# Decoder block: attention and mLSTM mixer, then a seven-product gated feed-forward

A Trainium2 kernel in Tile, and a series of changes to it. Each change is traced through the code, then its result is given.

The kernel runs four blocks of 512 tokens through a mixer (softmax attention and an mLSTM branch, then `residual_out`, which writes `x1`) and then a gated feed-forward over two halves of 1024 tokens, with each product formed as seven half-size products. Most matmul operands are split into a high and a low float32r part and multiplied three times into PSUM. Side work such as `hprep`, `h_combine` and `ada_stream` runs as generators that `tick` steps by an estimated clock `now[0]`, so the clock decides where their instructions stand in the code order. Tile derives the waits from that code order, and slots come from shared tags such as `big` (9), `raw` (2), `split` (4) and `ob` (5). `run2` loads weights and prepares parts a few places ahead of the part whose matmuls are being issued.

## The kernel

This version passes the check below. Parts that the changes do not touch are left out, as marked.

~~~python
import math
from contextlib import ExitStack
import numpy as np
import concourse.bass as bass
import concourse.tile as tile
from concourse import mybir
from concourse.masks import make_identity
F32 = mybir.dt.float32
F32R = mybir.dt.float32r
I32 = mybir.dt.int32
U32 = mybir.dt.uint32
AF = mybir.ActivationFunctionType
ALU = mybir.AluOpType
AX = mybir.AxisListType
PSUM = bass.MemoryType.PSUM
P = 128
S = 2048
D = 1024
KD = D // P
TB = 512
NT = TB // P
NBLK = S // TB
FF = 2816
NFF = FF // P
T2 = 1024
NP = NFF // 2
HQ, HKV, HD = 8, 2, 64
GQ = HQ // HKV
MH, MD = 4, 128
EPS = 1e-6
NEG = -1.0e30
L_X, L_HT = 16000.0, 1400.0
L_ROPE, L_ROPEK, L_QK, L_ATT2 = 5000.0, 2100.0, 1500.0, 3500.0
L_GATE, L_SCAN = 1800.0, 3000.0
L_SOFT, L_PT, L_PV = 8000.0, 1300.0, 1000.0
L_ML, L_KW, L_OUT, L_STATE = 3200.0, 2600.0, 1500.0, 1500.0
L_S, L_LN = 1800.0, 5000.0
ADA = [(0, 256, (0,)), (256, 256, ()), (512, 256, ()), (768, 256, ())]
ADA_AHEAD = (1, 3, 4)
C_Q, C_K, C_QM, C_KM, C_VM, C_OM, C_IF, C_GA, C_GM = 0, 512, 768, 1280, 1792, 2304, 2816, 2824, 3848
PI = math.pi
# ... lines 42 to 53 left out
def decoder_block(ctx: ExitStack, tc: tile.TileContext, a: dict, out: bass.AP, dbg=None):
    nc = tc.nc
    V, A, G, T = nc.vector, nc.scalar, nc.gpsimd, nc.tensor
# ... lines 57 to 59 left out
    const = ctx.enter_context(tc.tile_pool(name="const", bufs=1))
    const.tile([P, 8], F32, name="const_end")
    small = ctx.enter_context(tc.tile_pool(name="small", bufs=2))
    small.tile([P, 8], F32, name="small_end", bufs=1)
    wpool = ctx.enter_context(tc.tile_pool(name="wpool", bufs=2))
    hpool = ctx.enter_context(tc.tile_pool(name="hpool", bufs=1))
    bpool = ctx.enter_context(tc.tile_pool(name="bpool", bufs=9))
    ps_acc = ctx.enter_context(tc.tile_pool(name="ps_acc", bufs=4, space=PSUM))
    ps_mix = ctx.enter_context(tc.tile_pool(name="ps_mix", bufs=4, space=PSUM))
    mpool = p1.enter_context(tc.tile_pool(name="mpool", bufs=1))
    tpool = p1.enter_context(tc.tile_pool(name="tpool", bufs=1))
    opool = ctx.enter_context(tc.tile_pool(name="opool", bufs=1, side="right"))
    kvp = p1k.enter_context(tc.tile_pool(name="kvp", bufs=1, side="right"))
    uid = [0]
    def nm(s):
        uid[0] += 1
        return f"{s}{uid[0]}"
    def acc_tile():
        return ps_acc.tile([P, 512], F32, tag="acc", name=nm("acc"))
    def mix_tile():
        return ps_mix.tile([P, 512], F32, tag="mix", name=nm("mix"))
    def tx(shape, dtype=F32):
        return tpool.tile(shape, dtype, tag="tx", name=nm("tx"), bufs=6)
    def tm(shape, dtype=F32):
        return mpool.tile(shape, dtype, tag="tm", name=nm("tm"), bufs=9)
    def big(shape, dtype=F32):
        t = bpool.tile([P, 2048], dtype, tag="big", name=nm("big"))
        return t.rearrange("p (k c) -> p k c", k=shape[0])
    w_ada = a["w_ada"][0]
    def load_x(src, big, i):
        xb = big([2, D])
        nc.sync.dma_start(xb, src[i * 256:(i + 1) * 256, :].rearrange("(t p) c -> p t c", p=P))
# ... lines 92 to 119 left out
    c_sb = const.tile([P, KD], F32, name="c_sb")
    nc.sync.dma_start(c_sb, a["c"].rearrange("o (p k) -> (o p) k", k=KD))
    b_if = const.tile([P, 8], F32, name="b_if")
    nc.sync.dma_start(b_if, a["b_if"].to_broadcast([P, 8]))
    sinks = const.tile([P, HQ], F32, name="sinks")
    nc.sync.dma_start(sinks, a["attn_sinks"].to_broadcast([P, HQ]))
    ada_raws = {c0: load_ada(c0, n) for c0, n, _ in ADA[:ADA_AHEAD[0]]}
    ident = const.tile([P, P], F32, name="ident")
    make_identity(nc, ident)
    ones = const.tile([P, P], F32, name="ones")
    V.memset(ones, 1.0)
    m_prev = const.tile([P, P], F32, name="m_prev")
    G.affine_select(out=m_prev, in_=ones, pattern=[[1, P]], compare_op=ALU.is_gt, fill=0.0, base=0, channel_multiplier=-1)
    mt_cur = const.tile([P, P], F32, name="mt_cur")
    G.affine_select(out=mt_cur, in_=ones, pattern=[[1, P]], compare_op=ALU.is_ge, fill=0.0, base=0, channel_multiplier=-1)
    mt_prev = const.tile([P, P], F32, name="mt_prev")
    V.tensor_scalar(mt_prev, mt_cur, -1.0, 1.0, op0=ALU.mult, op1=ALU.add)
    cneg = const.tile([P, P], F32, name="cneg")
    V.tensor_scalar(cneg, mt_prev, NEG, None, op0=ALU.mult)
    negc = const.tile([P, P], F32, name="negc")
    G.memset(negc, NEG)
    nhalf = const.tile([P, 4], F32, name="nhalf")
    G.memset(nhalf, -0.5)
    half_pi = const.tile([P, 1], F32, name="half_pi")
    G.memset(half_pi, PI / 2)
    inv_freq = const.tile([P, HD // 2], F32, name="inv_freq")
# ... lines 146 to 148 left out
    cols = const.tile([P, P], F32, name="cols")
# ... lines 150 to 158 left out
    pos = const.tile([P, S // P], F32, name="pos")
# ... lines 160 to 162 left out
    def mm(o, lhsT, rhs, start, stop, resumed=False):
        n = int(np.prod(rhs.shape[1:]))
        now[0] += max(110.0, n * 0.422) if rhs.dtype == F32R else max(218.0, n * 1.7)
        T.matmul(o, lhsT=lhsT, rhs=rhs, start=start, stop=stop, skip_group_check=resumed)
    def transpose(o, i):
        now[0] += 110.0
        k = i.shape[0]
        T.transpose(o, i, ident[:k, :k])
    def spawn(gen, delay=0.0):
        st = [now[0] + delay, gen, False, False]
        streams.append(st)
        return st
    def step(st):
# ... lines 176 to 179 left out
        except StopIteration:
            st[2] = True
            streams.remove(st)
    def tick(banks=True):
        while True:
            due = [st for st in streams if st[0] <= now[0] and (banks or not st[3])]
            if not due:
                return
            step(min(due, key=lambda st: st[0]))
    def finish(sts):
        for st in sts:
            while not st[2]:
                now[0] = max(now[0], min(q[0] for q in streams))
                tick()
    RAWC = KD * 264
    def raw_tile(shape):
        n = int(np.prod(shape))
        t = wpool.tile([P, RAWC], F32, tag="raw", name=nm("raw"))
        return t[:, :n].rearrange("p (k c) -> p k c", k=shape[0])
    def split_tile(name):
        return wpool.tile([P, 1024], F32R, tag="split", name=nm(name), bufs=4)
    def split(src, shape, pair_heads=False, eng=V):
        n = int(np.prod(shape))
        hi, lo = split_tile("whi"), split_tile("wlo")
# ... lines 204 to 215 left out
    class Raw:
        def __init__(self, load):
            self.load, self.tile, self.left = load, None, 0
    class Piece:
        def __init__(self, raw, view, shape, mms, pair_heads=False):
            self.raw, self.view, self.shape, self.mms, self.pair_heads = raw, view, shape, mms, pair_heads
            self.wt = None
            raw.left += 1
    def mm3(ps, l, r, first, last):
        mm(ps, l[0], r[0], first, False)
        mm(ps, l[0], r[1], False, False)
        mm(ps, l[1], r[0], False, last)
    def raw_cols(w, nk, c0, n):
        def load():
            t = raw_tile([nk, n])
            nc.sync.dma_start(t, w[:, c0:c0 + n].rearrange("(k p) c -> p k c", p=P))
            return t
        return Raw(load)
    def raw_rows(w, k0, nk, c0):
        def load():
            t = raw_tile([nk, 512])
            nc.sync.dma_start(t, w[k0 * P:(k0 + nk) * P, c0:c0 + 512].rearrange("(k p) c -> p k c", p=P))
            return t
        return Raw(load)
    def feature_tile(raw, view, k, i, rhs, evac):
        def mms(wt):
            ps = acc_tile()
            for kk in range(k):
                mm3(ps, (wt[0][:, kk, :], wt[1][:, kk, :]), rhs(kk), kk == 0, kk == k - 1)
                yield
            evac(i, ps)
        return Piece(raw, view, [k, P], mms)
    def feature_tiles(w, k, c0, n, rhs, evac):
        for i0 in range(0, n, 2):
            raw = raw_cols(w, k, c0 + i0 * P, 2 * P)
            for j in range(2):
                yield feature_tile(raw, lambda t, j=j: t[:, :, j * P:(j + 1) * P], k, i0 + j, rhs, evac)
    def token_group(srcs, nk, n, lhs, evac, pair_heads=False, stagger=1):
        acc = []
        srcs = list(srcs)
        held = []
        def make(si, k0, kc):
            def mms(wt):
                if not acc:
                    acc.extend(acc_tile() for _ in range(NT))
                held.append((wt, k0, kc))
                if len(srcs) - stagger <= si < len(srcs) - 1:
                    return
                for t in range(NT):
                    for w_, k0_, kc_ in held:
                        for j in range(kc_):
                            kk = k0_ + j
                            mm3(acc[t][:, :n], lhs(kk, t), (w_[0][:, j, :], w_[1][:, j, :]), kk == 0, kk == nk - 1)
                            yield
                    if si == len(srcs) - 1:
                        evac(t, acc[t])
                held.clear()
            return mms
# ... lines 274 to 316 left out
    s1 = const.tile([P, KD], F32, name="s1")
    s2 = const.tile([P, KD], F32, name="s2")
    b1 = const.tile([P, 48], F32, name="b1")
    V.tensor_scalar(b1, cols[:, off["b_ada"]:off["b_ada"] + 48], 1.0, None, op0=ALU.add)
    sh1 = const.tile([P, KD], F32, name="sh1")
    sh2 = const.tile([P, KD], F32, name="sh2")
    gg_m = mpool.tile([P, D], F32, name="gg_m")
# ... lines 324 to 349 left out
    def ada_terms(acc, raw, k0, kn):
        for k in range(kn):
# ... lines 352 to 354 left out
            else:
                V.scalar_tensor_tensor(acc, raw[:, k, :], c_, acc, op0=ALU.mult, op1=ALU.add)
    def ada_first(c0, n, raws, on_pe):
        t0, nt = c0 // P, n // P
        acc = [tm([P, n]) for _ in range(2)]
# ... lines 360 to 376 left out
    def ada_stream(parts, gap):
        for part, kind in parts:
            for ch in range(4):
                c0 = part * D + ch * 256
                acc = small.tile([P, 256], F32, tag="acc_ada", name=nm("acc_ada"), bufs=1)
                for k0 in range(0, KD, 2):
                    raw = tx([P, 2, 256])
                    nc.sync.dma_start(raw, w_ada[:, c0:c0 + 256].rearrange("(p k) c -> p k c", k=KD)[:, k0:k0 + 2, :])
                    ada_terms(acc, raw, k0, 2)
                    yield gap
                if kind == "gate":
                    br = tx([1, 256])
                    nc.sync.dma_start(br, a["b_ada"][:, c0:c0 + 256])
                    V.tensor_tensor(acc[0:1, :], acc[0:1, :], br, op=ALU.add)
                    yield gap
                ada_tail(acc, part, ch, kind)
                yield gap
    def rsqrt_of_sumsq(ss, n, r=None):
        ms = small.tile([P, 4], F32, tag="ms", name=nm("ms"), bufs=4)
        V.tensor_scalar(ms[:, :n], ss, 1.0 / D, EPS, op0=ALU.mult, op1=ALU.add)
        if r is None:
            r = small.tile([P, 4], F32, tag="rs", name=nm("rs"), bufs=6)
        G.tensor_tensor(r[:, :n], ms[:, :n], nhalf[:, :n], op=ALU.pow)
        return r
    H = {}
    def hprep(key, src, big, s_c, sh_c, first=False):
        hi = hpool.tile([P, KD, TB], F32R, tag="hhi", name=nm("hhi"))
        lo = hpool.tile([P, KD, TB], F32R, tag="hlo", name=nm("hlo"))
        H[key] = hi, lo
        xs = []
        xbs = x_first if first else [load_x(src, big, i) for i in range(2)]
        for i in range(2):
            xb = xbs[i]
            ss = small.tile([P, 4], F32, tag="ss", name=nm("ss"), bufs=4)
            for t in range(2):
                for hf in range(2):
                    junk = tx([P, 512])
                    A.activation(junk, xb[:, t, hf * 512:(hf + 1) * 512], AF.Square, accum_out=ss[:, 2 * hf + t:2 * hf + t + 1])
            V.tensor_tensor(ss[:, 0:2], ss[:, 0:2], ss[:, 2:4], op=ALU.add)
            r = rsqrt_of_sumsq(ss[:, 0:2], 2)
            for t in range(2):
                if first:
                    A.activation(xb[:, t, :], xb[:, t, :], AF.Copy, scale=r[:, t:t + 1])
                else:
                    V.tensor_scalar(xb[:, t, :], xb[:, t, :], r[:, t:t + 1], None, op0=ALU.mult)
                xs.append(xb[:, t, :])
        yield L_X
        for k in range(KD):
            ps = mix_tile()
            for t in range(NT):
                transpose(ps[:, t * P:(t + 1) * P], xs[t][:, k * P:(k + 1) * P])
            A.activation(hi[:, k, :], ps, AF.Identity, scale=s_c[:, k:k + 1], bias=sh_c[:, k:k + 1])
            v = tx([P, 512])
            A.activation(v, ps, AF.Identity, scale=s_c[:, k:k + 1], bias=sh_c[:, k:k + 1])
            (G if first else V).tensor_tensor(lo[:, k, :], v, hi[:, k, :].bitcast(F32), op=ALU.subtract)
            yield L_HT
    rx = const.tile([P, S // P], F32, name="rx")
    def residual_out(nk, lhs, w, keep, resid, gg, dst, t0, late=None):
        st = {}
        def evac(hf, t, ps):
            if not st:
                st["ss"] = small.tile([P, 8], F32, tag="ss8", name=nm("ss8"), bufs=2)
                st["keep"] = keep([NT, 512])
            ss = st["ss"]
            junk = tx([P, 512])
            A.activation(junk, ps, AF.Square, accum_out=ss[:, hf * 4 + t:hf * 4 + t + 1])
            if late is not None and hf and not t:
                st["keep2"] = keep([NT, 512])
            y = st["keep"][:, t, :] if hf == 0 else tx([P, 512]) if late is None else st["keep2"][:, t, :]
            V.tensor_tensor(y, ps, gg[:, hf * 512:(hf + 1) * 512], op=ALU.mult)
            if hf == 0:
                return
            rest = norm_and_add(t, y)
            if late is None:
                for _ in rest:
                    pass
            else:
                late.append(rest)
        def norm_and_add(t, y):
            ss = st["ss"]
            s = small.tile([P, 1], F32, tag="ss1", name=nm("ss1"), bufs=4)
            V.tensor_tensor(s, ss[:, t:t + 1], ss[:, 4 + t:5 + t], op=ALU.add)
            r = rsqrt_of_sumsq(s, 1)
            sx = small.tile([P, 2], F32, tag="sx", name=nm("sx"), bufs=4)
            for h2 in range(2):
                c = slice(h2 * 512, (h2 + 1) * 512)
                xr = resid(t, c)
                yield 4000.0
                y0 = y if h2 else st["keep"][:, t, :]
                if h2:
                    V.scalar_tensor_tensor(xr, y0, r[:, 0:1], xr, op0=ALU.mult, op1=ALU.add)
                else:
                    A.activation(y0, y0, AF.Copy, scale=r[:, 0:1])
                    G.tensor_tensor(xr, y0, xr, op=ALU.add)
                nc.sync.dma_start(dst[t * P:(t + 1) * P, c], xr)
                yield 2000.0
                A.activation(y0, xr, AF.Square, accum_out=sx[:, h2:h2 + 1])
            V.tensor_tensor(sx[:, 0:1], sx[:, 0:1], sx[:, 1:2], op=ALU.add)
            rsqrt_of_sumsq(sx[:, 0:1], 1, rx[:, t0 + t:t0 + t + 1])
        for hf in range(2):
            yield from token_group(srcs_rows(w, nk, hf * 512), nk, 512, lhs, lambda t, ps, hf=hf: evac(hf, t, ps))
    def load_rows(src):
        def rows(t, c):
            xr = unit() if "pool" in F else tx([P, 512])
            nc.sync.dma_start(xr, src[t * P:(t + 1) * P, c])
            return xr
        return rows
    x1 = [tc.dram_tile([TB, D], F32, name=f"x1_{b}") for b in range(NBLK)]
    def rope_tables(b):
        def t_():
            return tx([P, NT, 32])
        y, t1, t2, fr = t_(), t_(), t_(), t_()
        V.tensor_tensor(y, inv_freq.unsqueeze(1).to_broadcast([P, NT, 32]),
                        pos[:, b * NT:(b + 1) * NT].unsqueeze(2).to_broadcast([P, NT, 32]), op=ALU.mult)
        MAG = 1.5 * 2.0 ** 23
        def rnd(dst, src, step, scale=None):
            if scale is None:
                V.tensor_scalar(dst, src, MAG * step, None, op0=ALU.add)
            else:
                V.tensor_scalar(dst, src, scale, MAG * step, op0=ALU.mult, op1=ALU.add)
            V.tensor_scalar(dst, dst, -MAG * step, None, op0=ALU.add)
        first = True
        for e in (20, 8):
            rnd(t1, y, 2.0 ** e)
            V.tensor_tensor(y, y, t1, op=ALU.subtract)
            turns = (2.0 ** e) / (2.0 * PI)
            f = turns - round(turns)
            fa = round(f * 4096.0) / 4096.0
            fb = round((f - fa) * 2.0 ** 24) / 2.0 ** 24
            fc = f - fa - fb
            sc = 2.0 ** -e
            rnd(t2, t1, 1.0, scale=fa * sc)
            V.scalar_tensor_tensor(t2, t1, fa * sc, t2, op0=ALU.mult, op1=ALU.subtract)
            if first:
                V.tensor_copy(fr, t2)
            else:
                V.tensor_tensor(fr, fr, t2, op=ALU.add)
            V.scalar_tensor_tensor(fr, t1, fb * sc, fr, op0=ALU.mult, op1=ALU.add)
            V.scalar_tensor_tensor(fr, t1, fc * sc, fr, op0=ALU.mult, op1=ALU.add)
            first = False
        rnd(t1, fr, 1.0)
        V.tensor_tensor(fr, fr, t1, op=ALU.subtract)
        p1, p2, p3 = _parts(2.0 * PI, (12, 12, None))
        def reduce_(z):
            rnd(t1, z, 1.0, scale=1.0 / (2.0 * PI))
            for p_ in (p1, p2, p3):
                V.scalar_tensor_tensor(z, t1, -p_, z, op0=ALU.mult, op1=ALU.add)
        reduce_(y)
        V.scalar_tensor_tensor(y, fr, 2.0 * PI, y, op0=ALU.mult, op1=ALU.add)
        reduce_(y)
        lim = float(np.nextafter(np.float32(PI), np.float32(0)))
        V.tensor_scalar(y, y, -lim, lim, op0=ALU.max, op1=ALU.min)
        V.scalar_tensor_tensor(t2, y, -1.0, y, op0=ALU.mult, op1=ALU.min)
        sin = small.tile([P, NT, 32], F32, tag="sin", name=nm("sin"), bufs=1)
        cos = small.tile([P, NT, 32], F32, tag="cos", name=nm("cos"), bufs=1)
        A.activation(sin, y, AF.Sin)
        A.activation(cos, t2, AF.Sin, bias=half_pi[:, 0:1])
        return sin, cos
    kth = kvp.tile([P, P + TB], F32R, name="kth")
    ktl = kvp.tile([P, P + TB], F32R, name="ktl")
    vat = kvp.tile([P, NT + 1, P], F32, name="vat")
    vmt = kvp.tile([P, NT, MH, MD + 1], F32, name="vmt")
    for t in range(NT):
        V.memset(vmt[:, t, :, MD:MD + 1], 1.0)
    hist = kvp.tile([P, 8, 3], F32, name="hist")
    V.memset(hist, 0.0)
    gt = kvp.tile([P, NT, 36], F32, name="gt")
    V.memset(gt, 0.0)
    rw = kvp.tile([68, TB], F32, name="rw")
    V.memset(rw, 0.0)
    mrow = kvp.tile([MH, TB + 1], F32, name="mrow")
    V.memset(mrow, 0.0)
    kvp.tile([P, 48], F32, name="kvp_end")
    C = {}
    def c_tile(n):
        C[n] = kvp.tile([P, MH, MD + 1], F32, tag="cst", name=nm("cst"), bufs=3)
# ... lines 553 to 562 left out
    def block(b):
        R = {}
        def lhs_h(kk, t):
            return tuple(p_[:, kk, t * P:(t + 1) * P] for p_ in H[b])
        def rhs_h(kk):
            return tuple(p_[:, kk, :] for p_ in H[b])
# ... lines 569 to 572 left out
        def rope(ps, heads, t):
            sin, cos = tables[b]
            W = heads * HD
# ... lines 576 to 590 left out
        def q_stream(t, y):
# ... lines 592 to 598 left out
            A.activation(hi, pv, AF.Copy, scale=HD ** -0.5)
            V.scalar_tensor_tensor(qtl[:, :, t * P:(t + 1) * P], pv, HD ** -0.5, hi.bitcast(F32), op0=ALU.mult, op1=ALU.subtract)
        R["qk"] = []
        def evac_q(t, ps):
            R["qk"].append(spawn(q_stream(t, rope(ps, HQ, t))))
        yield from token_group(srcs_rows(w_in, KD, C_Q), KD, 512, lhs_h, evac_q, pair_heads=True)
        def carry():
            if b > 0:
                V.tensor_copy(kth[:, :P], kth[:, TB:TB + P].bitcast(F32))
                V.tensor_copy(ktl[:, :P], ktl[:, TB:TB + P].bitcast(F32))
                V.tensor_copy(vat[:, 0, :], vat[:, NT, :])
        yield carry
        if b == 2:
            yield lambda: F.update(hc=spawn(h_combine(0, STAGED, 8500.0)))
        def load_kv():
            raw = raw_tile([KD, 264])
            nc.sync.dma_start(raw[:, :, :256], w_in[:, C_K:C_K + 256].rearrange("(k p) c -> p k c", p=P))
            nc.sync.dma_start(raw[:, :, 256:], w_in[:, C_IF:C_IF + 8].rearrange("(k p) c -> p k c", p=P))
            return raw
        def k_stream(t, y):
            yield L_ROPEK
            pt = mix_tile()
            transpose(pt[:, :P], y)
            hi = kth[:, (t + 1) * P:(t + 2) * P]
            A.copy(hi, pt[:, :P])
            V.tensor_tensor(ktl[:, (t + 1) * P:(t + 2) * P], pt[:, :P], hi.bitcast(F32), op=ALU.subtract)
        def evac_kv(t, ps):
# ... lines 626 to 631 left out
        def gates():
            fv = gt[:, :, 32:36]
            e_, u_, d_, l_, n_ = [small.tile([P, NT, 4], F32, tag=f"sp{i}", name=nm("sp"), bufs=1) for i in range(5)]
# ... lines 635 to 662 left out
            sm = small.tile([MH, 8], F32, tag="sm", name=nm("sm"), bufs=1)
# ... lines 664 to 669 left out
            mp = small.tile([P, MH, 8], F32, tag="mp", name=nm("mp"), bufs=1)
# ... lines 671 to 675 left out
            cl = small.tile([P, NT, 3, 4], F32, tag="cl", name=nm("cl"), bufs=1)
# ... lines 677 to 679 left out
            ex = small.tile([P, 3, NT, MH], F32, tag="ex", name=nm("ex"), bufs=1)
# ... lines 681 to 686 left out
        def attention(t):
# ... lines 688 to 693 left out
            mx = small.tile([P, HQ], F32, tag="mx", name=nm("mx"))
            nm_ = small.tile([P, HQ], F32, tag="nmx", name=nm("nmx"))
            sums = small.tile([P, HQ], F32, tag="sums", name=nm("sums"))
            es = small.tile([P, HQ], F32, tag="es", name=nm("es"))
# ... lines 698 to 723 left out
            for g in range(2):
# ... lines 725 to 729 left out
                V.reciprocal(sums[:, hs], sums[:, hs])
                G.tensor_tensor(sc[g], sc[g], sums[:, hs].unsqueeze(2).to_broadcast([P, GQ, P]), op=ALU.mult)
            yield L_SOFT
            pcs, pps = [], []
            for g in range(2):
                pt = mix_tile()
                for j in range(GQ):
                    transpose(pt[:, j * P:(j + 1) * P], sc[g][:, j, :])
                pc = tm([P, GQ, P])
                ptv = pt.rearrange("p (j q) -> p j q", j=GQ)
                V.tensor_tensor(pc, ptv, mt_cur.unsqueeze(1).to_broadcast([P, GQ, P]), op=ALU.mult)
                pcs.append(pc)
                if not first:
                    pp = tm([P, GQ, P])
                    V.tensor_tensor(pp, ptv, mt_prev.unsqueeze(1).to_broadcast([P, GQ, P]), op=ALU.mult)
                    pps.append(pp)
                yield L_PT if g == 0 else L_PV
            yps = mix_tile()
            for src_, tt, st_, sp_ in ((pcs, t + 1, True, first), (pps, t, False, True)):
                for g, p_ in enumerate(src_):
                    mm(yps[g * 64:(g + 1) * 64, :], vat[:, tt, g * 64:(g + 1) * 64], p_.rearrange("p j q -> p (j q)"), st_, sp_)
            now[0] -= 1500.0
            yv = yps.rearrange("p (j q) -> p j q", j=GQ)
            A.copy(yah[:, :, qs], yv)
            V.tensor_tensor(yal[:, :, qs], yv, yah[:, :, qs].bitcast(F32), op=ALU.subtract)
        def attention_pair(ts):
            for t in ts:
                yield from attention(t)
                yield 500.0
        def stage2():
            finish(R["qk"])
            R["att"] = [spawn(attention_pair((0, 2)), L_QK), spawn(attention_pair((1, 3)), L_QK + L_ATT2)]
            R["gs"] = [spawn(gates(), L_QK)]
# ... lines 763 to 825 left out
        def chunk_out(c):
# ... lines 827 to 837 left out
            den = small.tile([P, MH], F32, tag="den", name=nm("den"))
            st = small.tile([P, MH, 6], F32, tag="st", name=nm("st"))
            mv = small.tile([P, MH, 2], F32, tag="mv", name=nm("mv"))
            vr = small.tile([P, MH], F32, tag="vr", name=nm("vr"))
# ... lines 842 to 859 left out
            cf = small.tile([P, MH], F32, tag="cf", name=nm("cf"))
# ... lines 861 to 886 left out
        def branch_tiles(w, perm, rhs, evac):
            for i0 in range(0, KD, 4):
                def load(i0=i0):
                    raw = raw_tile([4, 512])
                    if perm:
                        for g in range(2):
                            nc.sync.dma_start(raw[g * 64:(g + 1) * 64],
                                              w[g * 256:(g + 1) * 256, i0 * P:i0 * P + 512].rearrange("(j d) c -> d j c", d=64))
                    else:
                        nc.sync.dma_start(raw, w[:, i0 * P:i0 * P + 512].rearrange("(k p) c -> p k c", p=P))
                    return raw
                raw = Raw(load)
                for i2 in range(0, 4, 2):
                    def mms(wt, i=i0 + i2):
                        hi, lo = rhs()
                        for j in range(2):
                            ps = acc_tile()
                            for kk in range(4):
                                mm3(ps, tuple(p_[:, kk, j * P:(j + 1) * P] for p_ in wt), (hi[:, kk, :], lo[:, kk, :]), kk == 0, kk == 3)
                                yield
                            evac(i + j, ps)
# ... lines 908 to 927 left out
        def evac_m(i, ps):
# ... lines 929 to 932 left out
            A.copy(hi, g_)
            G.tensor_tensor(lo, g_, hi.bitcast(F32), op=ALU.subtract)
        yield from branch_tiles(w_bm, False, lambda: (R["ymh"], R["yml"]), evac_m)
        def stage6():
            if b == 0:
                finish(R["ada_m"])
                R_ada.append(spawn(ada_stream([(4, "scale"), (3, "shift")], 9000.0)))
            if b == 1:
                finish(R_ada)
                R_ada.append(spawn(ada_stream([(5, "gate")], 12000.0)))
            if b + 1 < NBLK:
                R["hp"] = spawn(hprep(b + 1, x_d[(b + 1) * TB:(b + 2) * TB, :], big, s1, sh1))
                tables[b + 1] = rope_tables(b + 1)
        yield stage6
        if b + 1 == NBLK:
            yield lambda: [fetch(n_, i_) for n_, i_ in (("T4", 1), ("T1", 0), ("T1", 1))]
        last = list(residual_out(KD, lambda kk, t: tuple(R[m, kk // 4][:, kk % 4, t * P:(t + 1) * P] for m in ("mh", "ml")),
                                 a["w_out"][0], big, load_rows(x_d[b * TB:(b + 1) * TB, :]), gg_m, x1[b], b * NT,
                                 F["rest"] if b + 1 == NBLK else None))
        yield from last[:-1]
        if b + 1 == NBLK:
            yield lambda: F["ahead"](2)
        yield last[-1]
        if b + 1 < NBLK:
            yield lambda: finish([R["hp"]])
    R_ada = []
    PROD = (("11", "11"), ("12", "21"), ("S2", "T2"), ("22", "T4"), ("S1", "T1"), ("S3", "T3"), ("S4", "22"))
    IN_X = (0, 2, 4, 6)
    wg, wu, wdn = a["w_ffn_gate"][0], a["w_ffn_up"][0], a["w_ffn_down"][0]
    NB2 = S // T2
    HC = {}
    F = {"rest": []}
    as_d = [tc.dram_tile([P, 7, NP, TB], F32, name=f"as_d{i}") for i in range(NB2)]
    ws_d = tc.dram_tile([P, 4, NP, TB], F32, name="ws_d")
    def unit():
        return F["pool"].tile([P, TB], F32, tag="w", name=nm("w"), bufs=16)
    def quad(t):
        return t.rearrange("p (k c) -> p k c", k=4)
    def split_unit(src, hi=None, lo=None):
        if hi is None:
            t = split_tile("hl")
            hi, lo = t[:, :TB], t[:, TB:]
        v = (lambda t: quad(t)) if len(src.shape) == 3 else (lambda t: t)
        A.copy(v(hi), src)
        V.tensor_tensor(v(lo), src, v(hi).bitcast(F32), op=ALU.subtract)
        return hi, lo
    class Part:
        def __init__(self, raw, prep, mms, weave=False):
            self.raw, self.prep, self.mms, self.weave = raw, prep, mms, weave
            self.before = lambda: None
            raw.left += 1
    def run2(items):
        items = list(items)
        parts = [p for p in items if isinstance(p, Part)]
        raws = []
        for p in parts:
            if p.raw not in raws:
                raws.append(p.raw)
        nload = nprep = done = 0
        made = {}
        def advance(most=len(parts)):
            nonlocal nload, nprep
            while True:
                alive = sum(1 for r in raws[max(0, nload - 3):nload] if r.left)
                if nload < len(raws) and alive < 2:
                    raws[nload].tile = raws[nload].load()
                    nload += 1
                    continue
                if nprep < most and nprep < done + parts[nprep].ahead and parts[nprep].raw.tile is not None:
                    p = parts[nprep]
                    made[nprep] = p.prep()
                    p.raw.left -= 1
                    nprep += 1
                    continue
                return
# ... lines 1008 to 1018 left out
    NAMES = ("11", "21", "T2", "T4", "T1", "T3", "22")
    def open_hc():
        p1k.close()
        hcp = ctx.enter_context(tc.tile_pool(name="hcp", bufs=1, side="right", reuse_waits="tile"))
        for name, tag in (("11", "hhi"), ("21", "hlo")):
            t = hpool.tile([P, KD, TB], F32R, tag=tag, name=f"hc{name}")
            HC[name] = t[:, :4, :], t[:, 4:, :]
        t2h, t2l, t4h = [hcp.tile([P, 4, TB], F32R, name=f"hc{x}") for x in ("T2h", "T2l", "T4h")]
        hcp.tile([P, 8], F32, name="hc_end")
# ... lines 1028 to 1035 left out
    def ob():
        return opool.tile([P, TB], F32, tag="ob", name=nm("ob"), bufs=5)
    def fetch(name, i):
        nc.sync.dma_start(hc_part(name, i).bitcast(F32), hc_d[:, NAMES.index(name), i])
    STAGED, PLACED = True, False
    def h_combine(b2, staged, gap):
        def put(name, k, v):
            if staged:
                t = opool.tile([P, 2, TB], F32R, tag="os", name=nm("os"), bufs=1)
                split_unit(v, t[:, 0, :], t[:, 1, :])
                nc.sync.dma_start(hc_d[:, NAMES.index(name), :, k, :], t.bitcast(F32))
            else:
                split_unit(v, hc_part(name, 0)[:, k, :], hc_part(name, 1)[:, k, :])
                F["put"].add((name, k))
        def load(k, half, i):
            t = ob()
            c0 = (k + 4 * half) * P
            x_ = t.rearrange("p (t c) -> p t c", t=4)
            nc.sync.dma_start(x_, x1[b2 * 2 + i][:, c0:c0 + P].rearrange("(t p) c -> p t c", p=P))
            return x_
        def scaled(x_, i):
            t0 = b2 * 8 + i * 4
            V.tensor_tensor(x_, x_, rx[:, t0:t0 + 4].unsqueeze(2).to_broadcast([P, 4, P]), op=ALU.mult)
        def turned(x_, k, half):
            kk = k + 4 * half
            ps = mix_tile()
# ... lines 1062 to 1066 left out
        QUADS = ((0, 0), (0, 1), (1, 0), (1, 1))
# ... lines 1068 to 1070 left out
        for k in range(4):
# ... lines 1072 to 1090 left out
            put("T2", k, t2)
            yield gap
            put("T4", k, q.pop("21"))
            if k < 3:
                x_ = load(k + 1, 0, 0)
            yield gap
            put("T1", k, t1)
            yield gap
            put("T3", k, q.pop("12"))
            yield gap
            put("22", k, q.pop("22"))
            yield gap
    def rest_of_hc():
        for n_, i_ in (("T3", 0), ("T3", 1), ("22", 0), ("22", 1)):
            fetch(n_, i_)
    def a_operands(raw):
        st = {}
        def q(kh, nh):
            return raw.tile[:, kh * 4:kh * 4 + 4, nh * P:(nh + 1) * P]
        def make(name):
            def prep():
                if name == "11":
                    src = q(0, 0)
                elif name == "12":
                    src = q(1, 0)
                elif name == "22":
                    src = q(1, 1)
                else:
                    if name == "S2":
                        st["S1"], st["S2"] = quad(unit()), quad(unit())
                        V.tensor_tensor(st["S1"], q(0, 1), q(1, 1), op=ALU.add)
                        V.tensor_tensor(st["S2"], st["S1"], q(0, 0), op=ALU.subtract)
                        t = st["S2"]
                    elif name == "S1":
                        t = st["S1"]
                    else:
                        t = q(0, 1) if name == "S3" else q(1, 0)
                        V.tensor_tensor(t, *((q(0, 0), t) if name == "S3" else (t, st["S2"])), op=ALU.subtract)
                    src = t
                return split_unit(src)
            return prep
        return [make(x) for x, _ in PROD]
    def pair_parts(w, p, done):
        raw = raw_cols2(w, p)
        R = {}
        def make(i, prep):
            B = PROD[i][1]
            def mms(wt):
                hi, lo = quad(wt[0]), quad(wt[1])
                if i in IN_X:
                    if i == 0:
                        R["X"] = acc_tile()
                    ps = R["X"]
                else:
                    ps = mix_tile()
                for kk in range(4):
                    l, r = (hi[:, kk, :], lo[:, kk, :]), tuple(t[:, kk, :] for t in HC[B])
                    mm(ps, l[0], r[0], kk == 0 and i in (0, 1, 3, 5), False, True)
                    mm(ps, l[0], r[1], False, False, True)
                    mm(ps, l[1], r[0], False, kk == 3, True)
                    yield
                combine(i, ps, R, unit, done)
            pt = Part(raw, prep, mms)
            pt.ahead = 4
            return pt
        for i, prep in enumerate(a_operands(raw)):
            yield make(i, prep)
    def combine(i, ps, R, new, done):
# ... lines 1159 to 1172 left out
        elif i == 5:
            V.tensor_tensor(R["U2"], ps, R["U2"], op=ALU.add)
            V.tensor_tensor(R["U4"], ps, R["U4"], op=ALU.add)
            done("21", R["U2"], False)
            done("22", R["U4"], False)
        else:
            done("12", ps, True)
    def raw_cols2(w, p):
        def load():
            t = raw_tile([KD, 256])
            nc.sync.dma_start(t, w[:, p * 256:(p + 1) * 256].rearrange("(k p) c -> p k c", p=P))
            return t
        return Raw(load)
    def down_weights(p):
        st = {}
        def load():
            if not p:
                finish(F["rest"])
            st["raw"] = big([2, D])
            tc.keep_in_program_order(nc.sync.dma_start(st["raw"], wdn[p * 256:(p + 1) * 256, :].rearrange("(k p) c -> p k c", p=P)))
        def sums():
            q = {f"{k + 1}{h + 1}": st["raw"][:, k, h * TB:(h + 1) * TB] for k in range(2) for h in range(2)}
            for o, x, y in (("11", "12", "11"), ("12", "22", "12"), ("22", "22", "11"), ("21", "21", "22")):
                tc.keep_in_program_order(V.tensor_tensor(q[o], q[x], q[y], op=ALU.subtract))
            for i, n in enumerate(("11", "22", "12", "21")):
                nc.sync.dma_start(ws_d[:, i, p, :], q[n])
        return load, sums
    def gate_up(b2):
        late = None
        for p in range(NP):
            g = {}
# ... lines 1204 to 1215 left out
            def a_sums(p=p, g=g):
                a_ = g["all"]
                s1_, s2_, s4_ = unit(), unit(), unit()
                V.tensor_tensor(s1_, a_["21"], a_["22"], op=ALU.add)
                V.tensor_tensor(a_["21"], a_["11"], a_["21"], op=ALU.subtract)
                V.tensor_tensor(s2_, s1_, a_["11"], op=ALU.subtract)
                V.tensor_tensor(s4_, a_["12"], s2_, op=ALU.subtract)
                for n, t_ in (("S1", s1_), ("S3", a_["21"]), ("S2", s2_), ("S4", s4_)):
                    nc.sync.dma_start(as_d[b2][:, IDX[n], p, :], t_)
            gp, up = list(pair_parts(wg, p, done_g)), list(pair_parts(wu, p, done_u))
            if b2 and p == 0:
                for i, pt in enumerate(gp):
                    pt.before = lambda i=i: placed(PROD[i][1])
            load, sums = down_weights(p)
            yield from gp[:2]
            if late:
                yield late
            yield from gp[2:4]
            if b2 == 0:
                yield load
            yield from gp[4:] + up[:3]
            if b2 == 0:
                yield sums
            yield from up[3:]
            late = a_sums
        yield late
    IDX = {x: i for i, (x, _) in enumerate(PROD)}
    def down(b2):
        last = b2 + 1 == NB2
        R = [dict() for _ in range(NT)]
        Y = {}
        def load_ab(i, p0, n):
            def load():
                t = raw_tile([4, TB])
                nc.sync.dma_start(t[:, 0:n, :], as_d[b2][:, i, p0:p0 + n, :])
                bn = PROD[i][1]
                if bn[0] == "T":
                    nc.sync.dma_start(t[:, 2:2 + n, :], ws_d[:, int(bn[1]) - 1, p0:p0 + n, :])
                else:
                    kh, nh = int(bn[0]) - 1, int(bn[1]) - 1
                    nc.sync.dma_start(t[:, 2:2 + n, :], wdn[p0 * 256:(p0 + n) * 256, nh * TB:(nh + 1) * TB]
                                      .rearrange("(k h p) c -> h p k c", h=2, p=P)[kh])
                return t
            return Raw(load)
        ss = {}
        def done(t):
            def go(qd, y, in_psum):
                row, half = int(qd[0]) - 1, int(qd[1]) - 1
                tok = row * NT + t
                if tok not in ss:
                    ss[tok] = small.tile([P, 2], F32, tag="ss2", name=nm("ss2"), bufs=8)
                junk = unit()
                A.activation(junk, y, AF.Square, accum_out=ss[tok][:, half:half + 1])
                o = junk if in_psum else y
                V.tensor_tensor(o, y, F["gg"][:, half * TB:(half + 1) * TB], op=ALU.mult)
                Y[tok, half] = o
                if (tok, 1 - half) not in Y:
                    return
                s = small.tile([P, 1], F32, tag="ss1", name=nm("ss1"), bufs=4)
                V.tensor_tensor(s, ss[tok][:, 0:1], ss[tok][:, 1:2], op=ALU.add)
                r = rsqrt_of_sumsq(s, 1)
                blk, r0 = b2 * 2 + row, t * P
                for h2 in range(2):
                    c = slice(h2 * TB, (h2 + 1) * TB)
                    xr = unit()
                    nc.sync.dma_start(xr, x1[blk][r0:r0 + P, c])
                    V.scalar_tensor_tensor(xr, Y.pop((tok, h2)), r[:, 0:1], xr, op0=ALU.mult, op1=ALU.add)
                    nc.sync.dma_start(out[b2 * T2 + row * TB + r0:b2 * T2 + row * TB + r0 + P, c], xr)
            return go
        def make(raw, i, p, j):
            def prep():
                return split_unit(raw.tile[:, j, :]) + split_unit(raw.tile[:, 2 + j, :])
            def mms(ab):
                ah, al, bh, bl = ab
                if p == 0:
                    for t in range(NT):
                        if i == 0:
                            R[t]["X"] = acc_tile()
                        if i not in IN_X:
                            R[t]["Y"] = mix_tile()
                for t in range(NT):
                    ps = R[t]["X" if i in IN_X else "Y"]
                    c = slice(t * P, (t + 1) * P)
                    mm(ps, ah[:, c], bh, p == 0 and i in (0, 1, 3, 5), False, True)
                    mm(ps, ah[:, c], bl, False, False, True)
                    mm(ps, al[:, c], bh, False, p == NP - 1, True)
                    yield
                    if p == NP - 1:
                        combine(i, ps, R[t], unit, done(t))
            pt = Part(raw, prep, mms, weave=i in IN_X)
            pt.ahead = 2
            return pt
        if not last:
            def next_h():
                F["put"] = set()
                F["hp"] = spawn(h_combine(b2 + 1, PLACED, 3000.0))
            yield next_h
        for i in range(7):
            for p0 in range(0, NP, 2):
                n = min(2, NP - p0)
                raw = load_ab(i, p0, n)
                for j in range(n):
                    yield make(raw, i, p0 + j, j)
    def placed(name):
        st = F["hp"]
        while (name, 3) not in F["put"]:
            now[0] = max(now[0], st[0])
            step(st)
    def open_ffn():
        p1.close()
        F["pool"] = ctx.enter_context(tc.tile_pool(name="fpool", bufs=1, reuse_waits="tile"))
        unit()
        F["gg"] = F["pool"].tile([P, D], F32, name="gg_f")
# ... lines 1329 to 1348 left out
_INS = ["x", "c", "positions", "w_ada", "b_ada", "g_pre_mix", "g_post_mix", "w_in", "b_if", "conv_w", "conv_b",
# ... lines 1350 to 1354 left out
def kernel(**inputs):
# ... lines 1356 to 1359 left out
    for name in _INS:
        arr = np.ascontiguousarray(inputs[name])
        arrays[f"in_{name}_dram"] = arr
        aps[name] = nc.dram_tensor(f"in_{name}_dram", arr.shape, mybir.dt.from_np(arr.dtype), kind="ExternalInput").ap()
    out = nc.dram_tensor("out_0_dram", (1, S, D), F32, kind="ExternalOutput").ap()
# ... lines 1365 to 1368 left out
~~~

## The check

Each version is built for the chip and then run in the instruction-level simulator with its race detector on. The run must end, and the outputs must be finite and agree with the reference within bounds. A version can fail by a data race (a PSUM bank conflict among them), a semaphore race, a deadlock, NaN or inf, wrong values, a read of memory that it has not written, or a refusal by the build. The simulator fills memory that was never written with NaN and refuses most reads of bytes that still belong to an earlier tile. Tile gives a tile its slot at its first write; tiles of one tag take their slots in the order in which the code first writes them, while other ready work may be reordered; a deadlock over slots is found when the kernel is built.

## Change 1, to the kernel above

~~~diff
--- before.py
+++ after.py
@@ -163,7 +163,7 @@
     def mm(o, lhsT, rhs, start, stop, resumed=False):
         n = int(np.prod(rhs.shape[1:]))
         now[0] += max(110.0, n * 0.422) if rhs.dtype == F32R else max(218.0, n * 1.7)
-        T.matmul(o, lhsT=lhsT, rhs=rhs, start=start, stop=stop, skip_group_check=resumed)
+        return T.matmul(o, lhsT=lhsT, rhs=rhs, start=start, stop=stop, skip_group_check=resumed)
     def transpose(o, i):
         now[0] += 110.0
         k = i.shape[0]
@@ -398,6 +398,7 @@
             r = small.tile([P, 4], F32, tag="rs", name=nm("rs"), bufs=6)
         G.tensor_tensor(r[:, :n], ms[:, :n], nhalf[:, :n], op=ALU.pow)
         return r
+    WHOLE = mybir.DependencyInfo(mybir.DependencyClass.Sync, mybir.DependencyReason.DATA)
     H = {}
     def hprep(key, src, big, s_c, sh_c, first=False):
         hi = hpool.tile([P, KD, TB], F32R, tag="hhi", name=nm("hhi"))
@@ -737,7 +738,7 @@
                     transpose(pt[:, j * P:(j + 1) * P], sc[g][:, j, :])
                 pc = tm([P, GQ, P])
                 ptv = pt.rearrange("p (j q) -> p j q", j=GQ)
-                V.tensor_tensor(pc, ptv, mt_cur.unsqueeze(1).to_broadcast([P, GQ, P]), op=ALU.mult)
+                masked = V.tensor_tensor(pc, ptv, mt_cur.unsqueeze(1).to_broadcast([P, GQ, P]), op=ALU.mult)
                 pcs.append(pc)
                 if not first:
                     pp = tm([P, GQ, P])
@@ -940,15 +941,16 @@
             if b == 1:
                 finish(R_ada)
                 R_ada.append(spawn(ada_stream([(5, "gate")], 12000.0)))
+                R["hc"] = spawn(h_combine(0, STAGED, 9500.0), 20000.0)
+                F["hc"] = R["hc"]
             if b + 1 < NBLK:
                 R["hp"] = spawn(hprep(b + 1, x_d[(b + 1) * TB:(b + 2) * TB, :], big, s1, sh1))
                 tables[b + 1] = rope_tables(b + 1)
         yield stage6
         if b + 1 == NBLK:
-            yield lambda: [fetch(n_, i_) for n_, i_ in (("T4", 1), ("T1", 0), ("T1", 1))]
+            yield lambda: [fetch(n_, i_) for n_, i_ in (("T4", 1), ("T1", 0), ("T1", 1), ("T3", 0))]
         last = list(residual_out(KD, lambda kk, t: tuple(R[m, kk // 4][:, kk % 4, t * P:(t + 1) * P] for m in ("mh", "ml")),
-                                 a["w_out"][0], big, load_rows(x_d[b * TB:(b + 1) * TB, :]), gg_m, x1[b], b * NT,
-                                 F["rest"] if b + 1 == NBLK else None))
+                                 a["w_out"][0], big, load_rows(x_d[b * TB:(b + 1) * TB, :]), gg_m, x1[b], b * NT))
         yield from last[:-1]
         if b + 1 == NBLK:
             yield lambda: F["ahead"](2)
@@ -961,7 +963,7 @@
     wg, wu, wdn = a["w_ffn_gate"][0], a["w_ffn_up"][0], a["w_ffn_down"][0]
     NB2 = S // T2
     HC = {}
-    F = {"rest": []}
+    F = {"rest": [], "loads": 0, "deep": False}
     as_d = [tc.dram_tile([P, 7, NP, TB], F32, name=f"as_d{i}") for i in range(NB2)]
     ws_d = tc.dram_tile([P, 4, NP, TB], F32, name="ws_d")
     def unit():
@@ -993,8 +995,8 @@
         def advance(most=len(parts)):
             nonlocal nload, nprep
             while True:
-                alive = sum(1 for r in raws[max(0, nload - 3):nload] if r.left)
-                if nload < len(raws) and alive < 2:
+                alive = sum(1 for r in raws[max(0, nload - 5):nload] if r.left)
+                if nload < len(raws) and alive < (4 if F["deep"] else 2):
                     raws[nload].tile = raws[nload].load()
                     nload += 1
                     continue
@@ -1177,9 +1179,12 @@
             done("22", R["U4"], False)
         else:
             done("12", ps, True)
+    def raw2(shape):
+        F["loads"] += 1
+        return big(shape) if F["deep"] and F["loads"] % 2 else raw_tile(shape)
     def raw_cols2(w, p):
         def load():
-            t = raw_tile([KD, 256])
+            t = raw2([KD, 256])
             nc.sync.dma_start(t, w[:, p * 256:(p + 1) * 256].rearrange("(k p) c -> p k c", p=P))
             return t
         return Raw(load)
@@ -1236,6 +1241,8 @@
             yield from gp[4:] + up[:3]
             if b2 == 0:
                 yield sums
+                if p + 1 == NP:
+                    yield lambda: F.update(deep=True)
             yield from up[3:]
             late = a_sums
         yield late
@@ -1246,7 +1253,7 @@
         Y = {}
         def load_ab(i, p0, n):
             def load():
-                t = raw_tile([4, TB])
+                t = raw2([4, TB])
                 nc.sync.dma_start(t[:, 0:n, :], as_d[b2][:, i, p0:p0 + n, :])
                 bn = PROD[i][1]
                 if bn[0] == "T":
~~~

The change spawns an additional `h_combine(0, STAGED, 9500.0)` in block 1's `stage6`, fetches `T3` part 0 earlier, stops deferring the last `residual_out`, and lets `raw2` alternate loads between `big` and `raw`. Two things are to be checked: whether `x1[1]` and its `rx` columns are written before that stream reads them, and whether the five `ob` slots serve every `h_combine` stream alive at once.

`load(k, half, i)` reads `x1[b2 * 2 + i]`, so entry `(0, 1)` of `QUADS` reads `x1[1]`. Block 1's `residual_out`, after `stage6`, writes `x1[1]` and its `rx` columns. Its first write follows 174 matmuls of 216.064 and the 32 transposes of 110 in `hprep`, at 41,115. The stream starts at 20,000; even two gaps of 9500 per quadrant put that read at 39,000. This fault shows in the run, but a deadlock over slots is found earlier, at build.

`ob` has `bufs=5`. At `put("T2", k, t2)` one trip still needs `t2`, `t1` and the `21`, `12` and `22` of `q`: five tiles. Block 2 still spawns its own `h_combine`, 288 matmuls after `stage6`, four gaps into the new stream's first trip.

The second stream's first `load` takes one slot; the first stream holds the other four, and its next sum tile waits. Those four leave through puts that follow this sum. The second stream's quadrant leaves only after meeting its own next quadrant, an `ob` tile behind the waiting one. All five slots stay held.

Verdict: it deadlocks.

Result: the version deadlocked.

~~~text
DeadlockException: Deadlock detected!
Tile acc_ada1413_8011 (needed by I-8014, InstTensorScalarPtr from kernel.py::354) is waiting for a slot of tag 'acc_ada' of pool 'small' (bufs=1); all of that tag's slots are held by acc_ada1240_7106.
Tile ob1330_7542 (needed by I-7543, InstTensorTensor from kernel.py::1083) is waiting for a slot of tag 'ob' of pool 'opool' (bufs=5); all of that tag's slots are held by ob1153_6690, ob1207_6930, ob1257_7211, ob1289_7308, ob1329_7540.
Tile tx1466_8342 (needed by I-8343, InstTensorScalarPtr from kernel.py::779) is waiting for a slot of tag 'tx' of pool 'tpool' (bufs=6); all of that tag's slots are held by tx1399_7919, tx1414_8012, tx1427_8103, tx1444_8205, tx1460_8309, tx1465_8338.
[cut]
~~~

## Change 2, to the kernel above

This one passes the check and is taken as given; a later change starts from it.

~~~diff
--- before.py
+++ after.py
@@ -945,7 +945,7 @@
                 tables[b + 1] = rope_tables(b + 1)
         yield stage6
         if b + 1 == NBLK:
-            yield lambda: [fetch(n_, i_) for n_, i_ in (("T4", 1), ("T1", 0), ("T1", 1))]
+            yield lambda: [fetch(n_, i_) for n_, i_ in (("T4", 1), ("T1", 0), ("T1", 1), ("T3", 0))]
         last = list(residual_out(KD, lambda kk, t: tuple(R[m, kk // 4][:, kk % 4, t * P:(t + 1) * P] for m in ("mh", "ml")),
                                  a["w_out"][0], big, load_rows(x_d[b * TB:(b + 1) * TB, :]), gg_m, x1[b], b * NT,
                                  F["rest"] if b + 1 == NBLK else None))
~~~

## Change 3, on top of change 2

~~~diff
--- before.py
+++ after.py
@@ -608,8 +608,6 @@
                 V.tensor_copy(ktl[:, :P], ktl[:, TB:TB + P].bitcast(F32))
                 V.tensor_copy(vat[:, 0, :], vat[:, NT, :])
         yield carry
-        if b == 2:
-            yield lambda: F.update(hc=spawn(h_combine(0, STAGED, 8500.0)))
         def load_kv():
             raw = raw_tile([KD, 264])
             nc.sync.dma_start(raw[:, :, :256], w_in[:, C_K:C_K + 256].rearrange("(k p) c -> p k c", p=P))
@@ -940,6 +938,8 @@
             if b == 1:
                 finish(R_ada)
                 R_ada.append(spawn(ada_stream([(5, "gate")], 12000.0)))
+                R["hc"] = spawn(h_combine(0, STAGED, 9500.0), 20000.0)
+                F["hc"] = R["hc"]
             if b + 1 < NBLK:
                 R["hp"] = spawn(hprep(b + 1, x_d[(b + 1) * TB:(b + 2) * TB, :], big, s1, sh1))
                 tables[b + 1] = rope_tables(b + 1)
@@ -947,8 +947,7 @@
         if b + 1 == NBLK:
             yield lambda: [fetch(n_, i_) for n_, i_ in (("T4", 1), ("T1", 0), ("T1", 1), ("T3", 0))]
         last = list(residual_out(KD, lambda kk, t: tuple(R[m, kk // 4][:, kk % 4, t * P:(t + 1) * P] for m in ("mh", "ml")),
-                                 a["w_out"][0], big, load_rows(x_d[b * TB:(b + 1) * TB, :]), gg_m, x1[b], b * NT,
-                                 F["rest"] if b + 1 == NBLK else None))
+                                 a["w_out"][0], big, load_rows(x_d[b * TB:(b + 1) * TB, :]), gg_m, x1[b], b * NT))
         yield from last[:-1]
         if b + 1 == NBLK:
             yield lambda: F["ahead"](2)
@@ -1099,9 +1098,20 @@
             put("T3", k, q.pop("12"))
             yield gap
             put("22", k, q.pop("22"))
+            x_ = load(k, 1, 0)
+            yield gap
+            scaled(x_, 0)
+            put("T2", k, t2)
+            yield gap
+            q21 = turned(x_, k, 1)
+            yield gap
+            put("21", k, q21)
+            V.tensor_tensor(t2, q21, t2, op=ALU.subtract)
+            yield gap
+            put("T4", k, t2)
             yield gap
     def rest_of_hc():
-        for n_, i_ in (("T3", 0), ("T3", 1), ("22", 0), ("22", 1)):
+        for n_, i_ in (("T3", 1), ("22", 0), ("22", 1)):
             fetch(n_, i_)
     def a_operands(raw):
         st = {}
@@ -1186,14 +1196,14 @@
     def down_weights(p):
         st = {}
         def load():
-            if not p:
-                finish(F["rest"])
             st["raw"] = big([2, D])
-            tc.keep_in_program_order(nc.sync.dma_start(st["raw"], wdn[p * 256:(p + 1) * 256, :].rearrange("(k p) c -> p k c", p=P)))
+            nc.sync.dma_start(st["raw"], wdn[p * 256:(p + 1) * 256, :].rearrange("(k p) c -> p k c", p=P))
         def sums():
             q = {f"{k + 1}{h + 1}": st["raw"][:, k, h * TB:(h + 1) * TB] for k in range(2) for h in range(2)}
-            for o, x, y in (("11", "12", "11"), ("12", "22", "12"), ("22", "22", "11"), ("21", "21", "22")):
-                tc.keep_in_program_order(V.tensor_tensor(q[o], q[x], q[y], op=ALU.subtract))
+            V.tensor_tensor(q["11"], q["12"], q["11"], op=ALU.subtract)
+            V.tensor_tensor(q["12"], q["22"], q["12"], op=ALU.subtract)
+            V.tensor_tensor(q["22"], q["22"], q["11"], op=ALU.subtract)
+            V.tensor_tensor(q["21"], q["21"], q["22"], op=ALU.subtract)
             for i, n in enumerate(("11", "22", "12", "21")):
                 nc.sync.dma_start(ws_d[:, i, p, :], q[n])
         return load, sums
@@ -1223,9 +1233,6 @@
                 for n, t_ in (("S1", s1_), ("S3", a_["21"]), ("S2", s2_), ("S4", s4_)):
                     nc.sync.dma_start(as_d[b2][:, IDX[n], p, :], t_)
             gp, up = list(pair_parts(wg, p, done_g)), list(pair_parts(wu, p, done_u))
-            if b2 and p == 0:
-                for i, pt in enumerate(gp):
-                    pt.before = lambda i=i: placed(PROD[i][1])
             load, sums = down_weights(p)
             yield from gp[:2]
             if late:
~~~

The change spawns `h_combine(0)` in block 1's `stage6`, extends its loop with further `T2`, `21` and `T4` steps, and drops the deferred residual, the program-order pins and the `placed` hooks. Two things are to be checked: whether `x_` holds the tile that the next `k` iteration expects, and whether every `HC` operand of the second `gate_up` is placed before its matmuls are issued.

The tail runs `x_ = load(k + 1, 0, 0)` and later `x_ = load(k, 1, 0)`, so trip k + 1 starts from a wrong quadrant. The deleted hooks called `placed`, which stepped the stream until `(name, 3)` was in `F["put"]`; in the printed lines, only the 3000.0 pace now orders the second `gate_up`. Both faults lie after the first trip of `h_combine(0)`, which already breaks.

That stream is now spawned in block 1's `stage6`, ahead of `residual_out`, the writer of `x1[1]`. A `split` tile of 1024 columns holds two k slices, so `token_group` has four sources. Tile 0 of `hf` = 1 is evacuated after 96 + 72 + 6 = 174 matmuls of 216.064, or 37,595. The 32 transposes of 110 in `hprep` make it 41,115.

The stream starts at 20,000. Even two gaps of 9500 per quadrant put the `(0, 1)` load, which reads `x1[1]`, at 39,000. It is traced before every write of `x1[1]`, so Tile orders the writes after it, and the DMA reads 512 × 128 elements that are all NaN fill.

Verdict: it produces NaN or inf.

Result: the version produced NaN or inf.

~~~text
NonfiniteError: x1_1_192 has 65536 nan elements, 100%
~~~

## Change 4, to the kernel above

~~~diff
--- before.py
+++ after.py
@@ -163,7 +163,7 @@
     def mm(o, lhsT, rhs, start, stop, resumed=False):
         n = int(np.prod(rhs.shape[1:]))
         now[0] += max(110.0, n * 0.422) if rhs.dtype == F32R else max(218.0, n * 1.7)
-        T.matmul(o, lhsT=lhsT, rhs=rhs, start=start, stop=stop, skip_group_check=resumed)
+        return T.matmul(o, lhsT=lhsT, rhs=rhs, start=start, stop=stop, skip_group_check=resumed)
     def transpose(o, i):
         now[0] += 110.0
         k = i.shape[0]
@@ -398,6 +398,7 @@
             r = small.tile([P, 4], F32, tag="rs", name=nm("rs"), bufs=6)
         G.tensor_tensor(r[:, :n], ms[:, :n], nhalf[:, :n], op=ALU.pow)
         return r
+    WHOLE = mybir.DependencyInfo(mybir.DependencyClass.Sync, mybir.DependencyReason.DATA)
     H = {}
     def hprep(key, src, big, s_c, sh_c, first=False):
         hi = hpool.tile([P, KD, TB], F32R, tag="hhi", name=nm("hhi"))
@@ -737,17 +738,19 @@
                     transpose(pt[:, j * P:(j + 1) * P], sc[g][:, j, :])
                 pc = tm([P, GQ, P])
                 ptv = pt.rearrange("p (j q) -> p j q", j=GQ)
-                V.tensor_tensor(pc, ptv, mt_cur.unsqueeze(1).to_broadcast([P, GQ, P]), op=ALU.mult)
+                masked = V.tensor_tensor(pc, ptv, mt_cur.unsqueeze(1).to_broadcast([P, GQ, P]), op=ALU.mult)
                 pcs.append(pc)
                 if not first:
                     pp = tm([P, GQ, P])
-                    V.tensor_tensor(pp, ptv, mt_prev.unsqueeze(1).to_broadcast([P, GQ, P]), op=ALU.mult)
+                    masked = V.tensor_tensor(pp, ptv, mt_prev.unsqueeze(1).to_broadcast([P, GQ, P]), op=ALU.mult)
                     pps.append(pp)
                 yield L_PT if g == 0 else L_PV
             yps = mix_tile()
             for src_, tt, st_, sp_ in ((pcs, t + 1, True, first), (pps, t, False, True)):
                 for g, p_ in enumerate(src_):
-                    mm(yps[g * 64:(g + 1) * 64, :], vat[:, tt, g * 64:(g + 1) * 64], p_.rearrange("p j q -> p (j q)"), st_, sp_)
+                    ins = mm(yps[g * 64:(g + 1) * 64, :], vat[:, tt, g * 64:(g + 1) * 64], p_.rearrange("p j q -> p (j q)"), st_, sp_)
+                    if st_ and g == 0:
+                        tc.add_manual_dep(ins.ins, masked.ins.name, WHOLE, reason="both heads' products together")
             now[0] -= 1500.0
             yv = yps.rearrange("p (j q) -> p j q", j=GQ)
             A.copy(yah[:, :, qs], yv)
@@ -961,7 +964,7 @@
     wg, wu, wdn = a["w_ffn_gate"][0], a["w_ffn_up"][0], a["w_ffn_down"][0]
     NB2 = S // T2
     HC = {}
-    F = {"rest": []}
+    F = {"rest": [], "loads": 0, "deep": False}
     as_d = [tc.dram_tile([P, 7, NP, TB], F32, name=f"as_d{i}") for i in range(NB2)]
     ws_d = tc.dram_tile([P, 4, NP, TB], F32, name="ws_d")
     def unit():
@@ -993,8 +996,8 @@
         def advance(most=len(parts)):
             nonlocal nload, nprep
             while True:
-                alive = sum(1 for r in raws[max(0, nload - 3):nload] if r.left)
-                if nload < len(raws) and alive < 2:
+                alive = sum(1 for r in raws[max(0, nload - 5):nload] if r.left)
+                if nload < len(raws) and alive < (4 if F["deep"] else 2):
                     raws[nload].tile = raws[nload].load()
                     nload += 1
                     continue
@@ -1177,9 +1180,12 @@
             done("22", R["U4"], False)
         else:
             done("12", ps, True)
+    def raw2(shape):
+        F["loads"] += 1
+        return big(shape) if F["deep"] and F["loads"] % 2 else raw_tile(shape)
     def raw_cols2(w, p):
         def load():
-            t = raw_tile([KD, 256])
+            t = raw2([KD, 256])
             nc.sync.dma_start(t, w[:, p * 256:(p + 1) * 256].rearrange("(k p) c -> p k c", p=P))
             return t
         return Raw(load)
@@ -1236,6 +1242,8 @@
             yield from gp[4:] + up[:3]
             if b2 == 0:
                 yield sums
+                if p + 1 == NP:
+                    yield lambda: F.update(deep=True)
             yield from up[3:]
             late = a_sums
         yield late
@@ -1246,7 +1254,7 @@
         Y = {}
         def load_ab(i, p0, n):
             def load():
-                t = raw_tile([4, TB])
+                t = raw2([4, TB])
                 nc.sync.dma_start(t[:, 0:n, :], as_d[b2][:, i, p0:p0 + n, :])
                 bn = PROD[i][1]
                 if bn[0] == "T":
~~~

The change adds a manual dependency between attention's first value matmul and the last `masked` product, and lets `raw2` alternate weight loads between `big` and `raw`, up to four alive. Two things are to be checked: whether `add_manual_dep` makes the matmul wait on `masked` without closing a cycle, and whether `bpool` always has a slot for `raw2` that does not depend on later work.

`masked` ends as the last `V.tensor_tensor` of `g` = 1, traced before `yps` exists. The edge ties the first value matmul to that earlier instruction, which reads `pt` and a mask, never `yps`. For slots, an attention makes at most four products and `stage2` runs two attentions side by side; eight products fit the nine `tm` slots. The matmul waits on `masked`, and nothing that `masked` needs waits on the matmul.

The seven `HC` operands have fourteen halves: four in `hpool`, three in `hcp` (`T2h`, `T2l`, `T4h`), seven in `big`, which has nine slots. `deep` turns true only at `p + 1 == NP`, after `sums`, so the last `st["raw"]` leaves once its `ws_d` stores end.

From there odd loads use `big`, and four alive loads hold two: 7 + 2 = 9. Odd load n is issued when at most three loads are alive, so load n - 4 has been prepared. Its preparation needs `split` tiles and, in `gate_up`, two units, which the work of earlier parts frees. The two even loads match the two `raw` slots. Where a load or split is traced before the work that frees its slot, as at the flip of `deep`, that work belongs to an earlier part and does not need the waiting tile, so no circle forms. The load of product 0 that reads p = 10 of `as_d`, the sixth, needs the second one prepared, which `pt.ahead = 2` puts after the last `late`.

Verdict: it passes the check.

Result: the version passed the check.

## Change 5, on top of change 4

~~~diff
--- before.py
+++ after.py
@@ -964,7 +964,7 @@
     wg, wu, wdn = a["w_ffn_gate"][0], a["w_ffn_up"][0], a["w_ffn_down"][0]
     NB2 = S // T2
     HC = {}
-    F = {"rest": [], "loads": 0, "deep": False}
+    F = {"rest": [], "loads": 0, "deep": 2}
     as_d = [tc.dram_tile([P, 7, NP, TB], F32, name=f"as_d{i}") for i in range(NB2)]
     ws_d = tc.dram_tile([P, 4, NP, TB], F32, name="ws_d")
     def unit():
@@ -997,7 +997,7 @@
             nonlocal nload, nprep
             while True:
                 alive = sum(1 for r in raws[max(0, nload - 5):nload] if r.left)
-                if nload < len(raws) and alive < (4 if F["deep"] else 2):
+                if nload < len(raws) and alive < F["deep"]:
                     raws[nload].tile = raws[nload].load()
                     nload += 1
                     continue
@@ -1182,7 +1182,7 @@
             done("12", ps, True)
     def raw2(shape):
         F["loads"] += 1
-        return big(shape) if F["deep"] and F["loads"] % 2 else raw_tile(shape)
+        return big(shape) if F["deep"] > 2 and F["loads"] % (2 if F["deep"] == 4 else 3) == 1 else raw_tile(shape)
     def raw_cols2(w, p):
         def load():
             t = raw2([KD, 256])
@@ -1243,7 +1243,7 @@
             if b2 == 0:
                 yield sums
                 if p + 1 == NP:
-                    yield lambda: F.update(deep=True)
+                    yield lambda: F.update(deep=3)
             yield from up[3:]
             late = a_sums
         yield late
@@ -1290,8 +1290,15 @@
                     V.scalar_tensor_tensor(xr, Y.pop((tok, h2)), r[:, 0:1], xr, op0=ALU.mult, op1=ALU.add)
                     nc.sync.dma_start(out[b2 * T2 + row * TB + r0:b2 * T2 + row * TB + r0 + P, c], xr)
             return go
+        ahead = 4 if last else 3
+        made = [0]
         def make(raw, i, p, j):
+            roomy = made[0] % ahead in ((0, 2) if last else (0,))
+            made[0] += 1
             def prep():
+                if roomy:
+                    t = big([4, TB], F32R)
+                    return split_unit(raw.tile[:, j, :], t[:, 0, :], t[:, 1, :]) + split_unit(raw.tile[:, 2 + j, :], t[:, 2, :], t[:, 3, :])
                 return split_unit(raw.tile[:, j, :]) + split_unit(raw.tile[:, 2 + j, :])
             def mms(ab):
                 ah, al, bh, bl = ab
@@ -1311,7 +1318,7 @@
                     if p == NP - 1:
                         combine(i, ps, R[t], unit, done(t))
             pt = Part(raw, prep, mms, weave=i in IN_X)
-            pt.ahead = 2
+            pt.ahead = ahead
             return pt
         if not last:
             def next_h():
@@ -1324,6 +1331,8 @@
                 raw = load_ab(i, p0, n)
                 for j in range(n):
                     yield make(raw, i, p0 + j, j)
+            if i == 5 and not last:
+                yield lambda: F.update(deep=4)
     def placed(name):
         st = F["hp"]
         while (name, 3) not in F["put"]:
~~~

The change makes `F["deep"]` a load count, raised to 3 and, after product 5 of the first `down`, to 4, and prepares more `down` parts ahead, some split into `big` tiles. Two things are to be checked: whether `bpool` holds the `raw2` loads, the roomy splits and the live `HC` operands together during product 6, and whether four `split` slots cover the remaining parts prepared ahead.

Of fourteen `HC` halves, `hpool` holds four and `hcp` three; seven stay in `big` for the second `gate_up`, leaving two of nine slots. The first `gate_up` makes 22 loads, so product 6 has loads 59 to 64 and parts 66 to 76. With `deep` at 4, odd load 63 (parts 74 and 75) goes to `big`. After part 71 is prepared only 62, 63 and 64 are alive, so load 65, the next `gate_up`'s first, takes the ninth slot.

Two plain parts of every three need four `split` tiles, exactly the tag's count; parts 73 and 74 hold them.

Part 72 is roomy (72 % 3 == 0) and finds `big` full. Load 63 leaves after part 75's split, roomy too and queued behind 72. Load 65's parts need `split` tiles, freed by 73's matmuls, which accumulate into `X` after 72's. The seven halves wait for `gate_up`. Load 66 finds both `raw` slots held: load 62 awaits part 72's split, load 64 part 76's. The circle is closed.

Verdict: it deadlocks.

Result: the version deadlocked.

~~~text
DeadlockException: Deadlock detected!
Tile raw3042_18106 (needed by I-18107, InstDMACopy from kernel.py::1189) is waiting for a slot of tag 'raw' of pool 'wpool' (bufs=2); all of that tag's slots are held by raw2990_17877, raw3030_18019.
Tile big3039_18083 (needed by I-18084, InstTensorCopy from kernel.py::979) is waiting for a slot of tag 'big' of pool 'bpool' (bufs=9); all of that tag's slots are held by big2229_12751, big2230_12753, big2231_12755, big2269_13028, big2270_13030, big2271_13032, big2272_13034, big3025_17990, big3038_18068.
Tile hl3053_18176 (needed by I-18177, InstTensorCopy from kernel.py::979) is waiting for a slot of tag 'split' of pool 'wpool' (bufs=4); all of that tag's slots are held by hl3040_18100, hl3041_18103, hl3046_18129, hl3047_18132.
[cut]
~~~

## Change 6, on top of change 4

~~~diff
--- before.py
+++ after.py
@@ -964,7 +964,7 @@
     wg, wu, wdn = a["w_ffn_gate"][0], a["w_ffn_up"][0], a["w_ffn_down"][0]
     NB2 = S // T2
     HC = {}
-    F = {"rest": [], "loads": 0, "deep": False}
+    F = {"rest": [], "loads": 0, "deep": 2}
     as_d = [tc.dram_tile([P, 7, NP, TB], F32, name=f"as_d{i}") for i in range(NB2)]
     ws_d = tc.dram_tile([P, 4, NP, TB], F32, name="ws_d")
     def unit():
@@ -997,7 +997,7 @@
             nonlocal nload, nprep
             while True:
                 alive = sum(1 for r in raws[max(0, nload - 5):nload] if r.left)
-                if nload < len(raws) and alive < (4 if F["deep"] else 2):
+                if nload < len(raws) and alive < F["deep"]:
                     raws[nload].tile = raws[nload].load()
                     nload += 1
                     continue
@@ -1182,7 +1182,7 @@
             done("12", ps, True)
     def raw2(shape):
         F["loads"] += 1
-        return big(shape) if F["deep"] and F["loads"] % 2 else raw_tile(shape)
+        return big(shape) if F["deep"] > 2 and F["loads"] % (2 if F["deep"] == 4 else 3) == 1 else raw_tile(shape)
     def raw_cols2(w, p):
         def load():
             t = raw2([KD, 256])
@@ -1243,7 +1243,7 @@
             if b2 == 0:
                 yield sums
                 if p + 1 == NP:
-                    yield lambda: F.update(deep=True)
+                    yield lambda: F.update(deep=3)
             yield from up[3:]
             late = a_sums
         yield late
@@ -1290,8 +1290,15 @@
                     V.scalar_tensor_tensor(xr, Y.pop((tok, h2)), r[:, 0:1], xr, op0=ALU.mult, op1=ALU.add)
                     nc.sync.dma_start(out[b2 * T2 + row * TB + r0:b2 * T2 + row * TB + r0 + P, c], xr)
             return go
+        ahead = 4 if last else 3
+        made = [0]
         def make(raw, i, p, j):
+            roomy = made[0] % ahead in ((0, 2) if last else (0,))
+            made[0] += 1
             def prep():
+                if roomy:
+                    t = big([4, TB], F32R)
+                    return split_unit(raw.tile[:, j, :], t[:, 0, :], t[:, 1, :]) + split_unit(raw.tile[:, 2 + j, :], t[:, 2, :], t[:, 3, :])
                 return split_unit(raw.tile[:, j, :]) + split_unit(raw.tile[:, 2 + j, :])
             def mms(ab):
                 ah, al, bh, bl = ab
@@ -1311,7 +1318,7 @@
                     if p == NP - 1:
                         combine(i, ps, R[t], unit, done(t))
             pt = Part(raw, prep, mms, weave=i in IN_X)
-            pt.ahead = 2
+            pt.ahead = ahead
             return pt
         if not last:
             def next_h():
@@ -1324,6 +1331,8 @@
                 raw = load_ab(i, p0, n)
                 for j in range(n):
                     yield make(raw, i, p0 + j, j)
+        if not last:
+            yield lambda: F.update(deep=4)
     def placed(name):
         st = F["hp"]
         while (name, 3) not in F["put"]:
~~~

The change makes `F["deep"]` a load count, raised to 3 and, after the first `down`, to 4, and prepares more `down` parts ahead, some split into `big` tiles. Two things are to be checked: whether `bpool` slots for the second `down`'s first roomy splits come free without waiting on work queued behind them, and whether the `split` slots suffice where `gate_up` and `down` parts overlap.

Seven `HC` halves sit in `big`, beside four in `hpool` and three in `hcp`, leaving two of nine slots. In the first `down`, `deep` is 3: one `big` load alive and one roomy part in three, 7 + 2. After its last part `deep` is 4; `gate_up` has no roomy part and two odd loads, again 7 + 2. Ahead of the second `down`, loads 87 and 89 hold those two, so its part 0 waits for an `HC` half. Parts are prepared in order, so every `gate_up` split precedes it and comes from loads up to 86. Those matmuls run without part 0, and the `T4` products, then `T1` and the rest, free halves.

At the first border parts 74 and 76 hold four `split` tiles and part 75 is in `big`. A `gate_up` part takes one tile and waits for 74's matmuls, whose operands are written.

At the second border `ahead` is 4: three `gate_up` parts and roomy part 0 use three tiles; two with plain part 1 use four; one with parts 1 and 2 uses three; parts 1 and 3 use four.

Verdict: it passes the check.

Result: the version passed the check.
